# A change to a kernel

A Trainium2 kernel in raw Bass. Each change is traced through the code before it is run; then its result is given, and at the end why.

## The inputs

From the reference program:

~~~python
D_MODEL = 1024
BATCH = 1
SEQ = 256
DEPTH = 2
GRID_W = 64
CTX_LEN = 256
D_SSM = 512
SSM_GROUP = 16
N_SSM_GROUPS = D_SSM // SSM_GROUP
SSM_STATE = 64
D_CONV = 512
CONV_WIDTH = 31
CONV_PAD = CONV_WIDTH // 2
D_MIX = D_SSM + D_CONV
D_IN = D_SSM + 2 * D_CONV
D_FF = 2816
N_EXPERTS = 8
TOP_K = 2
D_FF_EXPERT = 2816
N_MOD = 6
EPS = 1e-6
DT_MIN = 1e-3
DT_MAX = 1e-1
kernel_name = "hybrid_s5_conformer_moe_dit"
~~~

The reference program's inputs, by name, type and shape:

~~~text
x: float32 [1, 256, 1024]
c: float32 [1, 1024]
ctx: float32 [1, 256, 1024]
c_ctx: float32 [1024]
w_ada: float32 [2, 1024, 6144]
b_ada: float32 [2, 6144]
g_pre_mix: float32 [2, 1024]
g_post_mix: float32 [2, 1024]
g_pre_ffn: float32 [2, 1024]
g_post_ffn: float32 [2, 1024]
w_in: float32 [2, 1024, 1536]
ssm_lam_re: float32 [2, 2, 32, 64]
ssm_lam_im: float32 [2, 2, 32, 64]
ssm_log_dt: float32 [2, 2, 32]
ssm_b_re: float32 [2, 2, 32, 64, 16]
ssm_b_im: float32 [2, 2, 32, 64, 16]
ssm_c_re: float32 [2, 2, 32, 16, 64]
ssm_c_im: float32 [2, 2, 32, 16, 64]
ssm_d: float32 [2, 512]
ssm_w_glu: float32 [2, 512, 512]
ssm_b_glu: float32 [2, 512]
conv_w: float32 [2, 31, 512]
conv_b: float32 [2, 512]
conv_ln_g: float32 [2, 512]
conv_ln_b: float32 [2, 512]
w_out: float32 [2, 1024, 1024]
ffn_w_gate: float32 [1, 1024, 2816]
ffn_w_up: float32 [1, 1024, 2816]
ffn_w_down: float32 [1, 2816, 1024]
moe_w_router: float32 [1, 1024, 8]
moe_b_router: float32 [1, 8]
moe_w_gate: float32 [1, 8, 1024, 2816]
moe_w_up: float32 [1, 8, 1024, 2816]
moe_w_down: float32 [1, 8, 2816, 1024]
~~~

## The kernel

This version passes the check below. Parts that the changes do not touch are left out, as marked.

~~~python
from contextlib import ExitStack
import concourse.bass as bass
from concourse import mybir
ALU = mybir.AluOpType
ACT = mybir.ActivationFunctionType
AX_X = mybir.AxisListType.X
F32 = mybir.dt.float32
I32 = mybir.dt.int32
U32 = mybir.dt.uint32
P = 128
HP = 64
TWO_PI = 6.283185307179586
# ... lines 13 to 18 left out
def hybrid_backbone(nc, x, c, ctx_in, c_ctx, w_ada, b_ada, g_pre_mix, g_post_mix, g_pre_ffn, g_post_ffn, w_in,
# ... lines 20 to 22 left out
    _, S, D = x.shape
    T = 2 * S
    L = w_ada.shape[0]
    KC = D // P
# ... lines 27 to 34 left out
    CW = conv_w.shape[1]
    PAD = CW // 2
    FF = ffn_gate.shape[2]
    FN = FF // P
# ... lines 39 to 42 left out
    LAT = slice(S, T)
    ALL = slice(0, T)
    assert (S, D, L, DS, G, NS, GH, FN) == (256, 1024, 2, 512, 32, 64, 16, 22) and FE == FF
    with ExitStack() as stack:
        sems = {}
        def sem(name):
            if name not in sems:
                sems[name] = stack.enter_context(nc.semaphore(name))
            return sems[name]
# ... lines 52 to 61 left out
        ps = stack.enter_context(nc.psum_tensor("ps", [P, 8, 512], F32))
# ... lines 63 to 88 left out
        HALF = (slice(0, S), LAT)
# ... lines 90 to 104 left out
        TP = P // 4
# ... lines 106 to 131 left out
        before = sb("before", [P, P])
# ... lines 133 to 143 left out
        a1 = sb("a1", [P, 2, 64])
# ... lines 145 to 239 left out
        def cols(w, a, b, at=0):
            return at, w.shape[0] // P, b - a, w[:, a:b].rearrange("(k p) n -> p k n", p=P)
        FU = FN // 2
        FH = KC // 2
        Sums = view(0, [2, 4, FH, P], "j s k m")
        one_at = view(4096, [33], "x")
        Tsum = view(15872, [3, FH, 2, P], "n k i t")
        B_of = aT[:].rearrange("p k (h i t) -> p k i h t", i=2, h=2)
        def T_of(n):
            return B_of[:, 0:FH, :, 1, :] if n == 3 else Tsum[:, {1: 0, 2: 1, 4: 2}[n]]
# ... lines 250 to 255 left out
        down_T = {n: v.rearrange("p (k h t) -> p k h t", k=2, h=2) for n, v in
                  ((1, std[:]), (2, rstd[:]), (3, dg[:].rearrange("p a x -> p (a x)")), (4, sg[:, 0, :]))}
        y_half = lambda p, j, s: in_tiles(aT[:, 4 * j + 2 * p:4 * j + 2 * p + 2, :])[:, :, s]
        down_sq = [v.rearrange("p (m h t) -> p m h t", m=2, h=2) for v in
                   (work[:, 17408:17920], work[:, 17920:18432], work[:, 18432:18944], sg[:, 1, :],
                    work[:, 15872:16384], work[:, 16384:16896], work[:, 16896:17408], sg[:, 0, :])]
        h_sq = lambda k, s: by_half(hid[:, k, :])[:, 1 - s]
# ... lines 263 to 274 stand in the diff
            if p == 0:
                return 14 * FU + 7 * g + DOWN.index(n) + 1
            if n in (2, 4):
                return 14 * FU + 12 * NG + (2 if n == 2 else 4)
            return 14 * FU + 7 * NG + 5 * g + DOWN.index(n) + 1
        def down_summed(p, g, j):
            return 8 * FU + 8 * (NG * p + g) + j
        def down_combined(p, j):
            return 14 * FU + 7 * p + j
        def down_copied(p, j):
            return 4 * FU + 6 * p + j
# ... lines 286 to 294 left out
        steps, used, at = [], [], {}
        def add_block(l, u, b):
            at["ada", l, u, b] = len(steps)
            steps.append([(0, 2, NU, w_ada[l, 2 * P * b:2 * P * b + 2 * P, NU * u:NU * u + NU]
                           .rearrange("(k p) n -> p k n", p=P))])
            summed = [i for i in SUMMED if SUMMED[i] == (l, u, b)]
            used.append(("ada_part", summed_before(summed[0] + 1)) if summed else
                        ("ada_done", BLOCKS * UNITS.index((l, u)) + b + 1))
# ... lines 303 to 308 left out
        for l in range(L):
            at["in", l] = len(steps)
            steps += [[cols(w_in[l], 512 * i, 512 * i + 512)] for i in range(3)]
            used += [("u_done", 4 * l + 4), ("vg_done", MC * l + MC), ("vg_done", MC * l + MC)]
# ... lines 313 to 317 left out
            at["glu", l] = len(steps)
            steps += [[cols(w_glu[l], 0, DS)]]
            used += [(f"glu_done{l}", MC)]
            at["out", l] = len(steps)
            steps += [[cols(w_out[l], 512 * i, 512 * i + 512)] for i in range(2)]
            used += [("y_done5", 3 + i) if l else ("y_done1", 4 * i + 4 + KC) for i in range(2)]
            if l == 0:
                add_block(*UNITS[3], 0)
                for i in range(FU):
                    if i - 1 in SUMMED:
                        add_block(*SUMMED[i - 1])
# ... lines 329 to 335 stand in the diff
                        steps.append([(1024 * (2 * h + j), nk, 256, ffn_down[0][P * (FU * h + k0):P * (FU * h + k0 + nk),
                                       512 * j + 256 * p:512 * j + 256 * p + 256].rearrange("(k p) n -> p k n", p=P))
                                      for h in range(2) for j in range(2)])
                        used.append(("ffn_p", 14 * FU + 12 * NG + (1, 3, 4)[s] if p else 14 * FU + 14 * s + 14))
        grouped = {at["glu", l]: w_glu[l] for l in range(L)}
        grouped.update({at["out", l] + i: w_out[l][:, 512 * i:512 * i + 512] for l in range(L) for i in range(2)})
        landed = []
        per_slot = [0, 0, 0]
        for n, s in enumerate(steps):
            per_slot[n % 3] += 16 * (len(s) if n not in grouped else MC + (grouped[n].shape[0] > DS))
            landed.append(per_slot[n % 3])
# ... lines 347 to 350 left out
        def weights(n, i=0):
            a, k, w, _ = steps[n][i]
            return slot(n)[:, a:a + k * w].rearrange("p (k w) -> p k w", k=k)
        def sorted_glu(l):
            return slot(at["glu", l])[:, MC * DS:2 * MC * DS].rearrange("p (k w) -> p k w", k=MC)
# ... lines 356 to 432 left out
        for i in range(NI):
            sizes += [rows_per_block(i) * (FE if tiny(i) else 1024)] * blocks_in(i)
            gate_end.append(len(sizes))
# ... lines 436 to 439 left out
            up_end.append(len(sizes))
            n_parts += parts(i)
            turned.append(n_parts)
# ... lines 443 to 448 left out
        ARENA = KC * T + 4 * SLOT
        cell = 256
        places, after = [], []
        taken = {"arena": [-1] * (ARENA // cell), "norms": [-1], "Sg": [-1]}
        head = KC * T // cell
        for n, size in enumerate(sizes):
# ... lines 455 to 457 left out
            options = [(max(taken["arena"][head:head + need_cells]), 0, "arena")]
            if size == 2 * D:
                options.append((taken["norms"][0], 1, "norms"))
                if n >= LATE_FROM:
                    options.append((taken["Sg"][0], 2, "Sg"))
            prev, _, where = min(options)
            if where == "arena":
                places.append((where, head * cell))
                taken[where][head:head + need_cells] = [n] * need_cells
                head += need_cells
            else:
                places.append((where, 0))
                taken[where][0] = n
            after.append(max(prev, n - NSEM))
# ... lines 472 to 475 left out
        def wblock(n):
            where, at_ = places[n % n_blocks]
# ... lines 478 to 511 left out
        def _(sp):
            def load(n):
# ... lines 514 to 516 left out
                if n in grouped:
                    src = by_group(grouped[n][0:DS], 0)
                    for k in range(MC):
                        sp.dma_start(weights(n)[:, k, :], src[k // 2, k % 2]).then_inc(sem(f"ring_in{n % 3}"), 16)
# ... lines 521 to 524 left out
                for i, (_, _, _, src) in enumerate(steps[n]):
                    sp.dma_start(weights(n, i), src).then_inc(sem(f"ring_in{n % 3}"), 16)
# ... lines 527 to 547 left out
            for n in range(len(steps)):
# ... lines 549 to 556 left out
                if n == at["down"] + 2:
                    sp.wait_ge(sem("ffn_p"), 14 * FU)
                    load_b(1)
            def experts(ph, by_rank):
# ... lines 561 to 563 left out
                def load(n, src, order):
# ... lines 565 to 567 left out
                    if ph == 0 and after[m] < 0 and places[m][0] != "Sg":
                        at_ = places[m][1] if places[m][0] == "arena" else ARENA
                        if at_ < SLOT:
                            sp.wait_ge(sem("glu_done1"), MC)
                        elif at_ < 4 * SLOT:
                            sp.wait_ge(sem("y_done5"), 3 if at_ < 2 * SLOT else 4)
                    if after[m] >= 0:
                        sp.wait_ge(sem("block_used"), ph * n_blocks + after[m] + 1)
# ... lines 576 to 616 left out
        def _(pool):
# ... lines 618 to 644 left out
            pool.wait_ge(sem("ffn_p"), 14 * FU)
# ... lines 646 to 660 left out
        def _(act):
# ... lines 662 to 679 left out
            for k in range(KC):
                act.wait_ge(sem("x_turned"), k + 1)
                act.activation(hT[:, k, :], ps[:, 3 + k % 4, :], ACT.Copy).then_inc(sem("x_copied"), 1)
# ... lines 683 to 689 left out
            def copy_w(l, h, qq, banks):
                n = quarter(l, h, qq)
                for i in range(4):
                    act.wait_ge(sem("w_turned"), 4 * n + i + 1)
                    act.activation(Wst[:, i // 2, i % 2, 4 * qq:4 * qq + 4, :],
                                   ps[:, banks[i], :].rearrange("p (q x) -> p q x", q=4), ACT.Copy).then_inc(sem("w_copied"), 1)
            def spread_b(l, h, qq):
                for i in range(4):
                    d, r_ = i // 2, i % 2
                    b = Bb[:, r_, d, HQ * h + 4 * qq:HQ * h + 4 * qq + 4, :].rearrange("p q (s h) -> p q s h", s=1)
                    act.activation(table(l, h, qq, d)[:, r_].rearrange("p q (s h) -> p q s h", h=GH),
                                   b.broadcast_to([P, 4, CL, GH]), ACT.Copy).then_inc(sem("b_spread"), 1)
            def copy_u(l, i):
# ... lines 703 to 708 left out
                act.activation(dst[HP:P], src[:, 1], ACT.Copy).then_inc(sem(f"u_copied{l}"), 1)
# ... lines 710 to 716 left out
            def exchange(l, m):
                act.wait_ge(sem(f"gated{l}"), MC)
                for a in range(2):
                    to, fr = slice(HP * (1 - a), HP * (1 - a) + HP), slice(HP * a, HP * a + HP)
                    act.activation(exchanged(l, m)[to], apad[fr, m, l:2, PAD:PAD + S], ACT.Copy).then_inc(sem("exchanged"), 1)
# ... lines 722 to 740 left out
            def down_copies(p):
                for j, n in enumerate((1, 5)):
                    act.wait_ge(sem("ffn_p"), down_made(p, n))
                    to = y_half(p, 0, 0) if n == 1 else sq[:, 1, :].rearrange("p (m h t) -> p m h t", m=2, h=2)
                    act.activation(to, down_product(n), ACT.Copy).then_inc(sem("ffn_t"), 1)
            def down_square(p, j):
                h, s, done = ((0, 1, 3), (1, 1, 5), (0, 0, 6), (1, 0, 7))[j]
                act.wait_ge(sem("ffn_c"), down_combined(p, done))
                act.activation(down_sq[4 * p + j], y_half(p, h, s), ACT.Square, scale=D ** -0.5).then_inc(sem("ffn_t"), 1)
            def down_root(s, n):
                i = 5 + 2 * (1 - s) + n
                act.wait_ge(sem("stream_sum"), i)
                act.activation(std[:, HALF[s]], ps[:, 7 if s else 3, HALF[n]], ACT.Sqrt, bias=eps_t[:, 0:1]).then_inc(sem("stream_std"), 1)
# ... lines 754 to 783 left out
            def mixed_square(s, k):
                cs = HALF[s]
                act.wait_ge(*(sem("y_copied1"), KC * s + k + 1) if k < KC - 1 else (sem("y_done1"), KC * s + KC))
                act.activation(mixed_sq[:, k, cs], yE[:, k, cs] if k < KC - 1 else ps[:, k % 4, cs], ACT.Square, scale=D ** -0.5)\
                    .then_inc(sem("mixed_sq"), 1)
            def mixed_root(s):
                act.wait_ge(sem("stream_sum"), 2 * s + 1)
                act.activation(std[:, HALF[s]], ps[:, 6, HALF[s]], ACT.Sqrt, bias=eps_t[:, 0:1]).then_inc(sem("stream_std"), 1)
# ... lines 792 to 796 left out
            def added_root(s):
                act.wait_ge(sem("stream_sum"), 2 * s + 2)
                act.activation(std[:, HALF[s]], ps[:, 5 - s, 0:S], ACT.Sqrt, bias=eps_t[:, 0:1]).then_inc(sem("stream_std"), 1)
# ... lines 800 to 842 left out
            def copy_tokens(i0, i1):
                if i0 == 0:
                    act.wait_ge(sem("k_in1"), 16 * 15 * 4)
                for i in range(i0, i1):
# ... lines 847 to 849 left out
                    act.activation(to, ps[:, 2 + i % 3, :], ACT.Copy).then_inc(sem("htok_copied"), 1)
            def token_norm(tt, made, ready, src, total, total_e, to):
                for h in range(2):
# ... lines 853 to 855 left out
                    act.wait_ge(sem("tok_norm"), made + 1 + 2 * h)
# ... lines 857 to 881 left out
            for l in range(L):
# ... lines 883 to 886 left out
                def copy_t1(i):
# ... lines 888 to 890 left out
                    act.activation(T1[:, :, i, :], ps[:, i, :].rearrange("p (g h) -> p g h", h=GH), ACT.Copy).then_inc(sem("t1_copied"), 1)
                def copy_x(h):
                    for i in range(4):
# ... lines 894 to 901 left out
                        act.activation(o, src, ACT.Copy).then_inc(sem("x_states"), 1)
                def copy_r(h, qq, banks):
                    n = 4 * l + 2 * h + qq
                    for i in range(4):
                        act.wait_ge(sem("r_done"), 4 * n + (4 if n == 4 else 2 * (i // 2) + 2))
                        act.activation(R_of[qq][:, i // 2, i % 2], ps[:, banks[i], :].rearrange("p (q x) -> p q x", q=4),
                                       ACT.Copy).then_inc(sem("r_copied"), 1)
                def copy_yt(h, b):
                    act.wait_ge(sem("y_chunks"), 2 * (2 * l + h) + b + 1)
                    n = 2 if l else 4
                    act.activation(yt.rearrange("p t (q h) -> p q t h", h=GH)[:, n * b:n * b + n],
                                   ps[:, b, 0:P * n].rearrange("p (q t h) -> p q t h", q=n, h=GH), ACT.Copy)\
# ... lines 914 to 996 left out
                if l:
                    copy_tokens(3, 6)
                    act.wait_ge(sem("router_mm"), 1)
                    act.activation(crow, ps[0:1, 7, 0:NE], ACT.Copy).then_inc(sem("crow_copied"), 1)
# ... lines 1001 to 1012 left out
                    act.activation(root_tick[:], eps_t[:], ACT.Sqrt)
                    for tt in range(2):
                        token_norms(tt)
                else:
                    mixed_norms()
                    for b in range(2 * FU):
                        if b >= 2:
# ... lines 1020 to 1026 stand in the diff
                                act.activation(sg[:, i, :], sg[:, i, :], ACT.Silu).then_inc(sem("ffn_silu"), 1)
                    down_norms(lambda: copy_half(0))
            act.wait_ge(sem("top2"), 1)
            act.activation(gw[:, :, 1:2], gw[:, :, 0:1], ACT.Exp).then_inc(sem("gate_exp"), 1)
            def experts(ph):
                b0, t0, i0, p0 = ph * n_blocks, ph * n_parts, ph * NI, ph * NH
                def tokens_in(k, slots, src):
                    return act.activation(xg[:, k, slots], src, ACT.Identity, scale=amp[:, 1, 2, k, 1:2],
                                          bias=modT[:, 1, 3 * KC + k, 1:2])
                for k in range(KC):
                    act.wait_ge(sem("gathered"), 2 * KC * ph + 4 * (k // 4) + 4)
                    at_ = (HP + TP) * (k % 4)
                    tokens_in(k, FIRST, ps[:, 4 - 2 * (k // 4), at_:at_ + HP + TP]).then_inc(sem("moved"), 1)
                if ph == 0:
                    act.wait_ge(sem("gain_rows"), 1)
                    act.activation(arow.rearrange("p (b n) -> p b n", b=2), ps[:, 6:8, :], ACT.Copy).then_inc(sem("arow_copied"), 1)
# ... lines 1043 to 1046 left out
                def copy_gates():
                    for i in range(4):
                        act.wait_ge(sem("gates_turned"), 4 * ph + i + 1)
                        act.activation(Gt[:, 4 * (i // 2):4 * (i // 2) + 4, P * (i % 2):P * (i % 2) + P],
                                       ps[:, G_BANK[i % 2], :].rearrange("p (r s) -> p r s", r=4), ACT.Copy).then_inc(sem("moved"), 1)
                def copy_turned(i, j):
# ... lines 1053 to 1057 left out
                    act.activation(to[:, :, 0:rows],
                                   ps[:, 4, 0:P * nt].rearrange("p (t s) -> p t s", t=nt)[:, :, 0:rows],
                                   ACT.Copy).then_inc(sem("h_copied"), 1)
                def copy_y(p):
# ... lines 1062 to 1065 left out
                    if r < NW:
                        for g in range(2):
                            act.activation(yH[:, 512 * g:512 * g + 512], ps[:, 5 + g, :], ACT.Copy).then_inc(sem(f"y_ready{g}"), 1)
                        return
                    for q in range(2):
                        act.activation(yX[TP * (r - NW):TP * (r - NW) + TP, 256 * q:256 * q + 256],
                                       ps[TP * q:TP * q + TP, 6, 0:256], ACT.Copy)
                    for g in range(2):
                        act.activation(yH[HP * g:HP * g + HP, 512 * g:512 * g + 512], ps[HP * g:HP * g + HP, 5, :], ACT.Copy)\
                            .then_inc(sem(f"y_ready{g}"), 1)
                def copy_alone():
                    act.wait_ge(sem("block_used"), b0 + down_end[NI - 1])
                    act.wait_ge(sem("spread"), SPREADS * ph + 4 * (NH - 1))
                    for g in range(2):
                        for q in (2 * g, 2 * g + 1):
                            act.activation(yX[TP * (LAST - NW):TP * (LAST - NW) + TP, 256 * q:256 * q + 256],
                                           ps[TP * q:TP * q + TP, 6, 0:256], ACT.Copy)
                        act.activation(yD[HP * g:HP * g + HP, 512 * g:512 * g + 512], ps[HP * g:HP * g + HP, 5, :], ACT.Copy)\
                            .then_inc(sem(f"y_ready{g}"), 1)
                for i in range(NI):
# ... lines 1086 to 1094 left out
                    for rows, at_, to, n in hidden(i):
                        last = act.activation(hs[rows, to:to + n], ps[rows, 0:2, :].rearrange("p b n -> p (b n)")[:, at_:at_ + n],
# ... lines 1097 to 1107 left out
                for q in range(2):
                    last = act.activation(yX[P - TP:P, 256 * q:256 * q + 256], ps[TP * q:TP * q + TP, 7, 0:256], ACT.Copy)
# ... lines 1110 to 1131 left out
        def _(pe):
            def mm(o, lhs, rhs, start=True, stop=True):
                return pe.matmul(o, lhs, rhs, start=start, stop=stop)
# ... lines 1135 to 1236 left out
            def project_tokens(w_at, lhs, ready):
                for tt in range(2):
                    tok = slice(S + P * tt, S + P * tt + P)
                    for h in range(2):
# ... lines 1241 to 1244 left out
                        w = weights(w_at + h)
                        for j, k in enumerate((*range(MC, KC), *range(MC))):
# ... lines 1247 to 1253 left out
                            last = mm(ps[:, 4 + 2 * tt + h, :], lhs(k, tok), w[:, k, :], j == 0, j == KC - 1)
# ... lines 1255 to 1257 left out
            def modulation(n, b, bank):
# ... lines 1259 to 1261 left out
                else:
                    step_in(n)
                    w = weights(n)
                w = w.rearrange("p k (m j r) -> p k j m r", j=4, r=32)
                for i in range(2):
                    for j in range(4):
                        last = mm(ps[32 * j:32 * j + 32, bank, :], sc[:, 2 * b + i, :], w[:, i, j],
                                  b == 0 and i == 0, b == BLOCKS - 1 and i == 1)
                last.then_inc(sem("ada_done"), 1)
            def summed_modulation(bank, blocks, count):
                pe.wait_ge(sem("ada_part"), summed_before(blocks[-1] + 1))
                for s in streams_of(SUMMED[blocks[-1]][1]):
                    v = mod_sum[s].rearrange("p a i (m j r) -> p j (a i) m r", j=4, r=32)
                    for j in range(4):
                        last = mm(ps[32 * j:32 * j + 32, bank, :], one_at[:, 1 - s:33 - s], v[:, j],
# ... lines 1277 to 1279 left out
            modulation(at["ada", 0, 0, 0], 0, 7)
            norm()
            for b in range(1, BLOCKS):
                modulation(at["ada", 0, 0, b] if b < BLOCKS - 1 else None, b, 7)
# ... lines 1284 to 1288 left out
            def conv(l, m, k0=0, k1=CW):
# ... lines 1290 to 1295 left out
                for s in range(k0, k1):
# ... lines 1297 to 1309 left out
                    if s in placed.get((l, m), ()):
                        layer, u, b = placed[l, m][s]
                        modulation(at["ada", layer, u, b], b, ADA_BANK[layer, u])
            def mixed_sum(s):
                cs = HALF[s]
# ... lines 1315 to 1318 left out
            def added_sum(s):
                for k in range(KC):
                    pe.wait_ge(sem("added_sq"), KC * s + k + 1)
                    last = mm(ps[:, 5 - s, 0:S], ones[:], added_sq[:, k, HALF[s]], k == 0, k == KC - 1)
                last.then_inc(sem("stream_sum"), 1)
            def project_streams(rhs, ready):
                w_at = at["out", 0]
                for s in range(2):
                    for m in range(KC):
                        if s == 0 and m % 4 == 0:
                            step_in(w_at + m // 4)
                        if s or m >= 4:
                            pe.wait_ge(sem("y_copied1"), KC * s + m - 3)
                        w = weights(w_at + m // 4)
                        for j, k in enumerate((*range(MC, KC), *range(MC))):
                            if s == 0 and m == 0:
                                ready(k)
                            last = mm(ps[:, m % 4, HALF[s]], w[:, k, P * (m % 4):P * (m % 4) + P], rhs(k, HALF[s]), j == 0, j == KC - 1)
                        last.then_inc(sem("y_done1"), 1)
                        if s and m == 0:
                            mixed_sum(0)
                        if s and m == 4:
# ... lines 1341 to 1371 stand in the diff
                    make(b, 6, lambda k: s2[:, k, :], lambda k: T_of(2)[:, k])
                    make(b, 3, lambda k: s4[:, k, :], lambda k: B_of[:, FH + k, :, 1, :])
                    make(b, 7, lambda k: s3[:, k, :], lambda k: T_of(3)[:, k])
                    make(b, 4, lambda k: a2[:, FH + k, :], lambda k: T_of(4)[:, k])
                    if b == 2 * BLOCKS:
                        summed_modulation(7, range(1, BLOCKS), BLOCKS - 1)
                    if b == 2 * (SECOND + BLOCKS):
                        pe.wait_ge(sem("mod"), 4)
                        summed_modulation(7, range(SECOND, SECOND + BLOCKS), BLOCKS)
            def down_sum(s):
                o = ps[:, 7 if s else 3, HALF[0]].rearrange("p (h t) -> p h t", h=2)
# ... lines 1383 to 1385 left out
                pe.wait_ge(sem("ffn_t"), down_copied(1, 4 if s else 6))
# ... lines 1387 to 1389 left out
            def next_sum(s, k):
                pe.wait_ge(sem("added_sq"), KC * (3 - s) + k + 1)
                last = mm(ps[:, 7 if s else 3, HALF[1]].rearrange("p (h t) -> p h t", h=2), ones[:], h_sq(k, s), k == 0, k == KC - 1)
                if k == KC - 1:
                    last.then_inc(sem("stream_sum"), 1)
            def strassen_down():
                def bank_free(p, n):
                    if n in (1, 5):
                        pe.wait_ge(sem("ffn_t"), down_copied(0, (n + 3) // 4) if p else 4 * FU - 1 + n // 5)
                    else:
                        pe.wait_ge(sem("ffn_c"), down_combined(0, {6: 1, 3: 2, 7: 4, 2: 6, 4: 7}[n]) if p else
                                   14 * FU - 7 + {2: 1, 6: 2, 3: 3, 7: 5, 4: 7}[n])
                def part(n, k, m, lhs, rhs):
                    return mm(down_product(n)[:, m], lhs, rhs, k == 0 and m == 0, k == FU - 1 and m == 1)
                def blocks(p, s):
                    a11, a21, a12, a22 = [weights(at["down"] + 3 * p + s, i) for i in range(4)]
                    return a11, a12, a21, a22
                for p in range(2):
                    for g, (s, k0, nk) in enumerate(GROUPS):
                        if g == 0 or GROUPS[g - 1][0] != s:
                            step_in(at["down"] + 3 * p + s)
                        a11, a12, a21, a22 = blocks(p, s)
                        r0 = k0 - ROWS[s][0]
                        def make(n, lhs, rhs):
                            if g == 0:
                                bank_free(p, n)
                            for i in range(nk):
                                for m in range(2):
                                    last = part(n, k0 + i, m, lhs(i)[:, P * m:P * m + P], rhs(i))
                            last.then_inc(sem("ffn_p"), 1)
# ... lines 1420 to 1427 left out
                        make(3, lambda i: inner[:, 3, i, :], lambda i: by_half(hid[:, FU + k0 + i, :])[:, 1])
                        pe.wait_ge(sem("ffn_s"), down_summed(p, g, 7))
                        make(7, lambda i: inner[:, 2, i, :], lambda i: down_T[3][:, i])
                        if p == 0:
                            make(2, lambda i: a12[:, r0 + i, :], lambda i: by_half(hid[:, FU + k0 + i, :])[:, 0])
# ... lines 1433 to 1436 left out
                def second(s, between=lambda k: None):
                    a12, (r0, n) = blocks(1, s)[1], ROWS[s]
                    for k in range(r0, r0 + n):
                        for m in range(2):
                            last = part(2, k, m, a12[:, k - r0, P * m:P * m + P], by_half(hid[:, FU + k, :])[:, 0])
                        if k == FU - 1:
                            last.then_inc(sem("ffn_p"), 1)
                        between(k)
                def fourth(s):
# ... lines 1446 to 1449 left out
                    last.then_inc(sem("ffn_p"), 1)
# ... lines 1451 to 1464 left out
            for l in range(L):
                lat = LAT if l else ALL
                n0 = 4 * l
                n_in = at["in", l]
                def project_u(i):
                    w = weights(n_in)
# ... lines 1471 to 1475 left out
                def project_half(i, between=lambda k: None):
                    w, half, pair_ = weights(n_in), 1 - i // 2, i % 2
# ... lines 1478 to 1499 left out
                def project_vg(m, parts=(0, 1)):
                    for i in parts:
# ... lines 1502 to 1504 left out
                        w = weights(n_in + 1 + i)
# ... lines 1506 to 1566 left out
                def over_tiles(name, count, bank):
                    pe.wait_ge(sem(name), count)
                    mm(ps[:, bank, lat], ones[:], rstd[:, lat]).then_inc(sem("ln_sum"), 1)
# ... lines 1570 to 1687 left out
            def experts(ph):
# ... lines 1689 to 1698 left out
                for k in range(KC):
                    at_ = (HP + TP) * (k % 4)
# ... lines 1701 to 1738 left out
                def project_in(n, i, bank, between):
                    r, w = items[i][0], width(i)
                    def last_slots(n, d):
                        lhs = [xg[:, 2 * d + j, SLOT0[r] + HP:SLOT0[r + 1]] for j in range(2)]
# ... lines 1743 to 1747 left out
                    if tiny(i):
                        for k in range(KC):
# ... lines 1750 to 1753 left out
                            lhs = xg[:, k, SLOT0[r]:SLOT0[r + 1]]
                            for c in range(NC):
                                for g in range(CHUNK[c][1] // 256):
                                    at_ = 1024 * c + 256 * g
# ... lines 1758 to 1763 left out
                    for d in range(KC // 2):
# ... lines 1765 to 1768 left out
                        for j in range(2):
                            k = 2 * d + j
                            if heavy(i):
                                lhs = xg[:, k, P * r:P * r + P]
# ... lines 1773 to 1780 left out
                            else:
                                lhs = xg[:, k, SLOT0[r]:SLOT0[r] + HP]
# ... lines 1783 to 1792 left out
                def project_out(n, i, at=0, to=None, between=lambda d: None):
# ... lines 1794 to 1806 left out
                    for d in range(at, to or blocks):
                        pe.wait_ge(block_in(n), landed_at(n))
                        b = wblock(n)
                        for j in range(2):
# ... lines 1811 to 1819 left out
                            for g in range(2):
# ... lines 1821 to 1826 left out
                                else:
                                    at_ = HP * (1 - g)
# ... lines 1829 to 1903 left out
        def _(dve):
# ... lines 1905 to 1934 left out
            for l in range(L):
                for b, k in ((1, 0), (2, 1)):
                    src = ps[:, b, 256 * (b - 1):256 * (b - 1) + MC * L * CW].rearrange("p (m k) -> p m k", m=MC)
                    taken = slice(l * CW + k, (l + 1) * CW, 2)
                    dve.tensor_copy(cwT[:, 0:MT + 1 - k, taken], src[:, 0:MT + 1 - k, taken]).then_inc(sem("par"), 1)
# ... lines 1940 to 2143 left out
            def down_norm(s, n):
                dve.wait_ge(sem("stream_std"), 5 + 2 * (1 - s) + n)
# ... lines 2146 to 2166 left out
            def mixed_copy(s, m):
# ... lines 2168 to 2171 left out
                dve.tensor_copy(yE[:, m, cs], ps[:, m % 4, cs]).then_inc(sem("y_copied1"), 1)
# ... lines 2173 to 2182 left out
            def stream_norm(n, s):
                dve.wait_ge(sem("stream_std"), 2 * s + n)
                link(dve.reciprocal(rstd[:, HALF[s]], std[:, HALF[s]]))
            def mixed_add(s, k0, k1):
                cs, scaled = HALF[s], []
                dve.wait_ge(sem("y_copied1"), KC * s + KC)
# ... lines 2189 to 2201 left out
            def recur(l, h, within=None, after=None):
# ... lines 2203 to 2257 left out
                for d in range(2):
                    for r in range(2):
                        for i in range(2):
                            g = gpre[:, d, r if i == 0 else 1 - r].rearrange("p q (i b) -> p q i b", i=1)[:, :, :, bs].broadcast_to(shape)
                            k = aw[:, i, l, d, qs].rearrange("p q (i b) -> p q i b", b=1).broadcast_to(shape)
                            made = mark(tt_(prods[2 * r + i], g, k, ALU.mult))
# ... lines 2264 to 2276 left out
            for l in range(L):
# ... lines 2278 to 2322 left out
                def own_taps(k0, k1):
                    if k0 == 0:
                        dve.wait_ge(sem(f"gated{l}"), MC)
                    for k in range(k0, k1):
                        w = cwT[:, MT, l * CW + k:l * CW + k + 1]
                        for i in range(2) if l == 0 else (1 - k % 2,):
# ... lines 2329 to 2338 left out
                            tapped.append(mark(ins))
                    if k1 == CW:
                        if l:
                            need(tapped[-1])
                            tapped.append(mark(tt_(aT[:, MC + MT, LAT], aT[:, MC + MT, LAT], aT[:, 2, 0:S], ALU.add)))
# ... lines 2344 to 2347 left out
                def after():
# ... lines 2349 to 2354 left out
                recur(l, 1, within=within, after=after)
# ... lines 2356 to 2388 left out
                if l:
# ... lines 2390 to 2396 left out
                    def new_tokens(tt, made):
# ... lines 2398 to 2400 left out
                        need(made)
# ... lines 2402 to 2436 left out
                else:
# ... lines 2438 to 2456 left out
                    def weight_sums(b):
                        n, j = at["ffn", b // 2], b % 2
                        if j == 0:
                            dve.wait_ge(sem(f"ring_in{n % 3}"), landed[n])
                        if b >= 2:
                            dve.wait_ge(sem("ffn_p"), made(b - 2, 7))
                        a11, a12 = [weights(n, 2 * j)[:, FH * h:FH * h + FH, :] for h in range(2)]
                        a21, a22 = [weights(n, 2 * j + 1)[:, FH * h:FH * h + FH, :] for h in range(2)]
                        o = [Sums[:, j, i] for i in range(4)]
                        tt_(o[0], a21, a22, ALU.add).then_inc(sem("ffn_s"), 1)
                        tt_(o[2], a11, a21, ALU.subtract).then_inc(sem("ffn_s"), 1)
                        dve.wait_ge(sem("ffn_s"), 4 * b + 1)
                        tt_(o[1], o[0], a11, ALU.subtract).then_inc(sem("ffn_s"), 1)
                        dve.wait_ge(sem("ffn_s"), 4 * b + 3)
                        tt_(o[3], a12, o[1], ALU.subtract).then_inc(sem("ffn_s"), 1)
                    def combine(b, out, a, of, after=0, product_of=None):
                        if product_of:
                            dve.wait_ge(sem("ffn_p"), made(b, product_of))
                        if after:
                            dve.wait_ge(sem("ffn_c"), 7 * b + after)
                        tt_(out, a, of, ALU.add).then_inc(sem("ffn_c"), 1)
                    def down_blocks(p, g):
                        s, k0, nk = GROUPS[g]
                        n, r0 = at["down"] + 3 * p + s, k0 - ROWS[s][0]
                        a11, a21, a12, a22 = [weights(n, i)[:, r0:r0 + nk, :] for i in range(4)]
                        b11, b21 = [in_tiles(hid[:, FU * h + k0:FU * h + k0 + nk, :])[:, :, 0] for h in range(2)]
                        b12, b22 = [in_tiles(hid[:, FU * h + k0:FU * h + k0 + nk, :])[:, :, 1] for h in range(2)]
                        return n, nk, (a11, a12, a21, a22), (b11, b12, b21, b22)
                    def buffer_free(p, g, n):
                        if p or g:
                            dve.wait_ge(sem("ffn_p"), down_made(p, n, g - 1) if g else down_made(0, n))
# ... lines 2488 to 2525 left out
                    def combine_down(p, j):
                        y11, y12, y21, y22 = y_half(p, 0, 0), y_half(p, 0, 1), y_half(p, 1, 0), y_half(p, 1, 1)
                        sum1, p5 = [sq[:, i, :].rearrange("p (m h t) -> p m h t", m=2, h=2) for i in range(2)]
                        out, a, of, product_of, copied, after = (
                            (sum1, down_product(6), y11, 6, 1, 0), (y12, down_product(3), p5, 3, 2, 0), (y12, y12, sum1, 0, 0, 2),
                            (sum1, down_product(7), sum1, 7, 0, 3), (y22, p5, sum1, 0, 0, 4),
                            (y11, down_product(2), y11, 2, 0, 0), (y21, down_product(4), sum1, 4, 0, 4))[j - 1]
                        if product_of:
                            dve.wait_ge(sem("ffn_p"), down_made(p, product_of))
                        if copied:
                            dve.wait_ge(sem("ffn_t"), down_copied(p, copied))
                        if after:
                            dve.wait_ge(sem("ffn_c"), down_combined(p, after))
                        tt_(out, a, of, ALU.add).then_inc(sem("ffn_c"), 1)
                    def add_squares(p, s):
                        j = 0 if s else 2
                        dve.wait_ge(sem("ffn_t"), down_copied(p, 3 + j if p else 4 + j))
# ... lines 2543 to 2550 left out
                    first, second = [[B_of[:, FH * j:FH * j + FH, :, h, :] for h in range(2)] for j in range(2)]
                    dve.wait_ge(sem("a_ready2"), KC + FH)
# ... lines 2553 to 2560 left out
                    def weigh(i, first, last):
                        l, u, blk = SUMMED[i]
                        n, before_ = at["ada", l, u, blk], summed_before(i)
                        again = pieces(i) // 2
                        if first == 0:
# ... lines 2566 to 2569 left out
                            if i == SECOND:
                                dve.wait_ge(sem("ada_done"), BLOCKS * (UNITS.index((1, 0)) + 1))
                        for x in range(first, last):
                            k, s, q = x // again, streams_of(u)[x % again // 4], x % 4
                            o = mod_sum[s][:, q]
                            w = weights(n)[:, k, 512 * q:512 * q + 512].rearrange("p (i t) -> p i t", i=2)
# ... lines 2576 to 2581 left out
                    for b in range(2 * FU):
# ... lines 2583 to 2586 left out
                        if b + 1 < 2 * FU:
# ... lines 2588 to 2594 left out
                            modulate(1, 0, 7, rowsT)
                        if b == 2 * (SECOND + BLOCKS) + 2:
                            modulate(1, 1, 7, rowsT)
                        if i and j == 0:
                            dve.wait_ge(sem("hid_ready"), 2 * i)
                        first, second = (hid[:, i, :], hid[:, FU + i, :]) if j else (sg[:, 0, :], sg[:, 1, :])
                        c11, c12 = [by_half(first)[:, :, h] for h in range(2)]
# ... lines 2602 to 2626 stand in the diff
                            tt_(second, second, sg[:, 1, :], ALU.mult).then_inc(sem("hid_ready"), 1)
                        if late_part:
                            weigh(i, 2, 5)
                        if full_part:
                            weigh(i, 13 if two else 7, pieces(i))
                    dve.wait_ge(sem("hid_ready"), FN)
                    fourth_sum(0, 0)
# ... lines 2634 to 2856 left out
def kernel(**inputs):
# ... lines 2858 to 2863 left out
    for name in _INS:
        a = _np.ascontiguousarray(inputs[name])
        arrays[f"in_{name}_dram"] = a
        args.append(nc.dram_tensor(f"in_{name}_dram", a.shape, _mybir.dt.from_np(a.dtype), kind="ExternalInput").ap())
    for i, (shape, dtype) in enumerate(_OUTS):
        dt = _mybir.dt.from_np(_np.dtype(dtype))
        args.append(nc.dram_tensor(f"out_{i}_dram", shape, dt, kind="ExternalOutput").ap())
# ... lines 2871 to 2874 left out
~~~

## The check

Each version is built for the chip and then run in the instruction-level simulator with its race detector on. The run must end, and the outputs must be finite and agree with the reference within bounds. A version can fail by a data race, a semaphore race, a deadlock, NaN or inf, wrong values, a read of memory that it has not written, or a refusal by the build. The simulator fills memory that was never written with NaN and refuses most reads of bytes that still belong to an earlier tile. The race detector takes semaphore waits and drains, with what follows from them, as order. Queue order serves between TensorE's matmuls and transposes, except in the row-tile case below; on another engine it does not order a compute instruction's write after an earlier compute instruction's read, whatever the distance. It also counts as data races, when nothing orders them, two engines on one PSUM bank and 32-partition quadrant, reads included; two matmuls from different row tiles of one tiling mode into one bank and quadrant; and two Pool instructions in which different Q7 cores both read or both write the same 16 partitions, the cores being counted from each operand's start partition. A wait on an engine's compute instruction covers its earlier compute instructions. Most reads of SBUF or PSUM bytes last written under another tensor's name are refused, padding included.

## Change 1, to the kernel above

~~~diff
--- before.py
+++ after.py
@@ -263,12 +263,19 @@
         tok = lambda s, h: slice(S * h + P * s, S * h + P * s + P)
         PRODUCTS = (1, 2, 5, 6, 3, 7, 4)
         DOWN = (1, 5, 6, 3, 7, 2, 4)
-        def product(n):
-            return ps[:, PRODUCTS.index(n), 0:256].rearrange("p (i t) -> p i t", i=2)
+        EARLY = 3
+        def product(b, n):
+            bank, cols = PRODUCTS.index(n), HALF[0]
+            if bank < 2 and 0 < b < EARLY:
+                bank, cols = bank + 2 * b - 2, HALF[1]
+            return ps[:, bank, cols].rearrange("p (i t) -> p i t", i=2)
         def carried(b, n):
             return sq[:, b % 2, 256 * n:256 * n + 256].rearrange("p (i t) -> p i t", i=2)
         def made(b, n):
-            return 7 * b + PRODUCTS.index(n) + 1
+            at_ = PRODUCTS.index(n)
+            if b < EARLY:
+                return 2 * b + at_ + 1 if at_ < 2 else 2 * EARLY + 5 * b + at_ - 1
+            return 7 * b + at_ + 1
         def down_product(n):
             return ps[:, PRODUCTS.index(n), :].rearrange("p (m h t) -> p m h t", m=2, h=2)
         def down_made(p, n, g=NG - 1):
@@ -329,7 +336,7 @@
                     at["ffn", i] = len(steps)
                     steps.append([cols(w, FF // 2 * h + P * i, FF // 2 * h + P * i + P, 2048 * j + 1024 * h)
                                   for j, w in enumerate((ffn_gate[0], ffn_up[0])) for h in range(2)])
-                    used.append(("ffn_p", 14 * i + 14))
+                    used.append(("ffn_p", made(2 * i + 1, PRODUCTS[-1])))
                 at["down"] = len(steps)
                 for p in range(2):
                     for s, (k0, nk) in enumerate(ROWS):
@@ -1020,7 +1027,7 @@
                             act.wait_ge(sem("ffn_c"), 7 * b - 7)
                         for i, n in enumerate((1, 5)):
                             act.wait_ge(sem("ffn_p"), made(b, n))
-                            act.activation(carried(b, i), product(n), ACT.Copy).then_inc(sem("ffn_t"), 1)
+                            act.activation(carried(b, i), product(b, n), ACT.Copy).then_inc(sem("ffn_t"), 1)
                         if b % 2 == 0:
                             for i, n in enumerate((4, 7)):
                                 act.wait_ge(sem("ffn_c"), 7 * b + n)
@@ -1341,31 +1348,38 @@
                             added_sum(0)
             def strassen_in():
                 def make(b, n, lhs, rhs):
-                    if b == 0 and n < 3:
-                        pe.wait_ge(sem("y_copied1"), KC + (5 if n == 1 else 6))
+                    if b < EARLY and n < 3:
+                        pe.wait_ge(sem("y_copied1"), KC + 4 + n + 2 * max(b - 1, 0))
                     if b == 0 and n == 3:
                         pe.wait_ge(sem("stream_std"), 4)
                     if b == 0 and n >= 4:
                         pe.wait_ge(sem("ffn_tokens"), {5: 1, 6: 2, 7: 3, 4: 4}[n])
-                    if b:
+                    if b >= EARLY or b and n >= 3:
                         taken = {2: 1, 6: 2, 3: 3, 7: 5, 4: 7}
                         pe.wait_ge(*(sem("ffn_c"), 7 * b - 7 + taken[n]) if n in taken else
                                    (sem("ffn_t"), 2 * b - 2 + (1, 5).index(n) + 1))
                     for k in range(FH):
                         if b == 0 and n <= 2:
                             pe.wait_ge(sem("a_ready2"), (k if n == 1 else FH + k) + 1)
-                        last = mm(product(n), lhs(k), rhs(k), k == 0, k == FH - 1)
+                        last = mm(product(b, n), lhs(k), rhs(k), k == 0, k == FH - 1)
                     last.then_inc(sem("ffn_p"), 1)
-                for b in range(2 * FU):
+                def first_products(b):
                     i, j = b // 2, b % 2
                     if j == 0:
                         step_in(at["ffn", i])
-                    a1, a2 = weights(at["ffn", i], 2 * j), weights(at["ffn", i], 2 * j + 1)
-                    s1, s2, s3, s4 = [Sums[:, j, n] for n in range(4)]
+                    a1 = weights(at["ffn", i], 2 * j)
                     make(b, 1, lambda k: a1[:, k, :], lambda k: B_of[:, k, :, 0, :])
                     make(b, 2, lambda k: a1[:, FH + k, :], lambda k: B_of[:, FH + k, :, 0, :])
-                    if b == 0:
-                        added_sum(1)
+                first_products(0)
+                added_sum(1)
+                for b in range(1, EARLY):
+                    first_products(b)
+                for b in range(2 * FU):
+                    i, j = b // 2, b % 2
+                    if b >= EARLY:
+                        first_products(b)
+                    a2 = weights(at["ffn", i], 2 * j + 1)
+                    s1, s2, s3, s4 = [Sums[:, j, n] for n in range(4)]
                     pe.wait_ge(sem("ffn_s"), 4 * b + 1)
                     make(b, 5, lambda k: s1[:, k, :], lambda k: T_of(1)[:, k])
                     pe.wait_ge(sem("ffn_s"), 4 * b + 4)
@@ -2602,25 +2616,25 @@
                         c21, c22 = [by_half(second)[:, :, h] for h in range(2)]
                         sum1, p5 = carried(b, 0), carried(b, 1)
                         dve.wait_ge(sem("ffn_t"), 2 * b + 1)
-                        combine(b, c11, product(2), sum1, product_of=2)
+                        combine(b, c11, product(b, 2), sum1, product_of=2)
                         if full_part:
                             weigh(i, 5, 9 if two else 7)
-                        combine(b, sum1, product(6), sum1, after=1, product_of=6)
+                        combine(b, sum1, product(b, 6), sum1, after=1, product_of=6)
                         if two:
                             weigh(i, 9, 11)
                         dve.wait_ge(sem("ffn_t"), 2 * b + 2)
-                        combine(b, c12, product(3), p5, product_of=3)
+                        combine(b, c12, product(b, 3), p5, product_of=3)
                         combine(b, c12, c12, sum1, after=3)
                         if late_part:
                             weigh(i, 0, 2)
                         if two:
                             weigh(i, 11, 13)
-                        combine(b, sum1, product(7), sum1, after=4, product_of=7)
+                        combine(b, sum1, product(b, 7), sum1, after=4, product_of=7)
                         if j:
                             dve.wait_ge(sem("ffn_silu"), 2 * i + 1)
                             tt_(first, first, sg[:, 0, :], ALU.mult).then_inc(sem("hid_ready"), 1)
                         combine(b, c22, p5, sum1, after=5)
-                        combine(b, c21, product(4), sum1, product_of=4)
+                        combine(b, c21, product(b, 4), sum1, product_of=4)
                         if j:
                             dve.wait_ge(sem("ffn_silu"), 2 * i + 2)
                             dve.wait_ge(sem("ffn_c"), 7 * b + 7)
~~~

### Trace

1. Hunks in order.
   - `product(b, n)` gains a block index. For products 1 and 2 with 0 < b < 3 it changes the PSUM bank and takes columns `HALF[1]`.
   - `made` is renumbered for the `ffn_p` semaphore.
   - The `used` entry of a feed-forward weight step now calls `made(2 * i + 1, PRODUCTS[-1])`.
   - The ScalarE copy reads `product(b, n)`.
   - On TensorE, `make` changes its waits (`y_copied1`, `ffn_c`, `ffn_t`). The first products of blocks 0, 1 and 2 are issued up front, with `added_sum(1)` after block 0's.
   - The VectorE combines read `product(b, n)`.

2. Places of the products. `PRODUCTS = (1, 2, 5, 6, 3, 7, 4)` gives product 1 bank 0, product 2 bank 1, 5 bank 2, 6 bank 3, 3 bank 4, 7 bank 5 and 4 bank 6. S is 256, so `HALF[0]` is 0:256 and `HALF[1]` is 256:512.
   - b=0: product 1 in bank 0, product 2 in bank 1, columns 0:256.
   - b=1: bank + 2 - 2, so again banks 0 and 1, columns 256:512.
   - b=2: bank + 4 - 2, so banks 2 and 3, columns 256:512.
   - b=3 on: banks 0 and 1, columns 0:256.
   All bytes are distinct while live, and each tile is 256 fp32, inside one bank.

3. Does the new `made` match the issue order? Issue is 1,2 of b=0, then of b=1, then of b=2 (counts 1 to 6), then five products for each of b=0, 1 and 2.
   - made(0,1)=1, made(1,1)=3, made(2,2)=6.
   - made(0,5)=6+0+2-1=7 and made(0,4)=11.
   - made(1,5)=12, made(1,4)=16, made(2,4)=21.
   - made(3,1)=22, the next increment. The last block, b=21, gives made(21,4)=147+7=154=14*11, which the down phase uses as `14 * FU`.
   The numbering is exact.

4. Slot release. Step 0 of ffn is released at made(1,4)=16, after all products of blocks 0 and 1. Step 1 is released at made(3,4)=28, and block 2's early products (counts 5 and 6) fall before it. Does the early `step_in(at["ffn", 1])` need ffn 0 released? With three slots and at most one ada block printed between steps (`if i - 1 in SUMMED`), ffn 1 lies within two steps of ffn 0 and so in another slot. Lines 329 to 335 are shown in the diff, and no cycle appears.

5. Overwriting the projection results. Stream 1's outputs sit at `ps[:, m % 4, HALF[1]]`, and m=4..7 occupy banks 0..3.
   - Block 0: product 1 waits 8+4+1=13, product 2 waits 14.
   - Block 1: 13 and 14 again, for banks 0 and 1.
   - Block 2: 15 and 16, for banks 2 and 3.
   `y_copied1` 13 to 16 are the copies of m=4..7, so VectorE's reads are covered. ScalarE also reads bank 3 in `mixed_square(1, 7)`. That feeds the sum chain ending in `added_sum(1)`, which TensorE issues ahead of block 2's products and which waits `added_sq` up to 16. The residual depends on left-out norm lines, but the chain of sum, root and square is what the printed functions show.

6. `has_written`. The b=1 group in bank 0 starts with start=True, which clears the bits of the whole 2 KiB bank but not the data (the Trainium skill, PSUM page). Block 0's group in bank 0 already issued its last matmul, so nothing accumulates afterwards. Block 0's product 5 likewise opens bank 2 after b=2's product 1 closed. Values are intact on the TensorE side.

7. Who reads bank 0 while block 1 writes it? ScalarE at b=0 runs `act.wait_ge(sem("ffn_p"), made(b, n))` with made(0,1)=1, then `act.activation(carried(b, i), product(b, n), ACT.Copy)`, which reads bank 0 columns 0:256. TensorE's sequence is product 1 of b=0 (count 1), product 2 (count 2), `added_sum(1)`, then `make(1, 1)` into bank 0 columns 256:512.
   - `if b < EARLY and n < 3` waits `y_copied1` >= 13.
   - `if b >= EARLY or b and n >= 3` is False for b=1, n=1, so the old wait on `ffn_t` >= 1 is gone.
   - `b == 0 and n <= 2` is False, so there is no `a_ready2` wait.
   - b=1 has j=1, so there is no `step_in`.
   Does `added_sum(1)` supply the order? It waits for `added_sq`, produced before the copy in ScalarE's program, since `mixed_norms()` precedes the block loop. It therefore proves nothing about the later copy. In the other direction, the copy waits only count 1, while `make(1, 1)` raises count 3. The two accesses are unordered, on the same bank and all four quadrants. The columns differ, yet the PSUM page of the Trainium skill says a collision is per bank × quadrant, disjoint columns included.

8. The same for bank 1. VectorE's `combine(0, c11, product(0, 2), ...)` waits `ffn_t` >= 1 and `ffn_p` >= 2 and reads bank 1 columns 0:256. `make(1, 2)` writes bank 1 columns 256:512 with only `y_copied1` >= 14. The former `ffn_c` >= 1 wait is skipped. It is unordered too.

9. Middle trip, bank 2. ScalarE copies product(2,1) from bank 2 columns 256:512 after `ffn_c` >= 7 and `ffn_p` >= 5. TensorE's `make(2, 5)` writes bank 2 columns 0:256 after `ffn_t` >= 2*2-2+1+1=4, which is the copy of product(1,5), and `ffn_s` >= 9. Copy number 5 of `ffn_t` is the read in question, so a wait for 4 does not cover it. Bank 3 repeats this: VectorE reads product(2,2) after `ffn_t` >= 5, and `make(2, 6)` waits only `ffn_c` >= 9, i.e. block 1's combine 2.

10. Return to b=3. `make(3, 1)` waits `ffn_t` >= 5, the copy of product(2,1). ScalarE issues that after block 1's copies, so all earlier reads of bank 0 are covered. `make(3, 2)` waits `ffn_c` >= 15, the combine of product(2,2), so bank 1 is safe from there.

11. Weighing. Counts, addresses and values hold, and no cycle was found. The first fault met is step 7: TensorE writes bank 0 for block 1 while ScalarE's copy of block 0's product 1 from bank 0 has no ordering with it. Steps 8 and 9 add VectorE on bank 1 and both engines on banks 2 and 3. Some `mixed_norms` lines are left out, but they would have to wait on an `ffn_p` count above 2 to close step 7, and they could not close step 9. The forecast is a PSUM bank conflict reported as a data race.

Verdict before the run: it fails with a data race (chance of passing: 4 in 100).

### Result

The version failed with a data race.

~~~text
PsumBankConflict: PSUM bank conflict (core 0): Activation READ(ps) and the earlier PE WRITE(ps) both use PSUM bank 0, partitions 0-31, and nothing orders them: the earlier instruction is PE instruction #1156 and engine Activation is only synchronized with PE instructions through #1152.
Prior Instruction I-6237 :  PE Matmult out=[dt.float32@ps_set+256:[[4096, 128], [1, 256]]] in=[dt.float32@arena_set+17920:[[20480, 128], [1, 256]], dt.float32@arena_set+2432:[[20480, 128], [1, 128]]] start_tensor_calc=False stop_tensor_calc=True tile_size=(128, 128) tile_position=(0, 0)  update:S[ffn_p]++1
Current Instruction I-3598 : ACT Activation wait:S[ffn_p]>=1 out=[dt.float32@norms_set:[[2048, 128], [1, 256]]] in=[dt.float32@ps_set:[[4096, 128], [1, 256]], 0, 1, 0] func=ActivationFunctionType.Copy  update:S[ffn_t]++1
~~~

## Trying a fix

Step 7 found it: `ps_set+256` is block 1's product 1 in bank 0; the copy waits `ffn_p` >= 1. #1152 fits the end of `added_sum(1)`, four matmuls before #1156. Steps 8 and 9 name the same slip in banks 1, 2 and 3, mended here too.

~~~diff
--- before.py
+++ after.py
@@ -1027,5 +1027,5 @@
                             act.wait_ge(sem("ffn_c"), 7 * b - 7)
                         for i, n in enumerate((1, 5)):
-                            act.wait_ge(sem("ffn_p"), made(b, n))
+                            act.wait_ge(sem("ffn_p"), made((b or 1) if n == 1 else b, n))
                             act.activation(carried(b, i), product(b, n), ACT.Copy).then_inc(sem("ffn_t"), 1)
                         if b % 2 == 0:
@@ -1359,4 +1359,6 @@
                         pe.wait_ge(*(sem("ffn_c"), 7 * b - 7 + taken[n]) if n in taken else
                                    (sem("ffn_t"), 2 * b - 2 + (1, 5).index(n) + 1))
+                    if b == EARLY - 1 and n in (5, 6):
+                        pe.wait_ge(*(sem("ffn_t"), 2 * b + 1) if n == 5 else (sem("ffn_c"), 7 * b + 1))
                     for k in range(FH):
                         if b == 0 and n <= 2:
@@ -2486,5 +2488,5 @@
                     def combine(b, out, a, of, after=0, product_of=None):
                         if product_of:
-                            dve.wait_ge(sem("ffn_p"), made(b, product_of))
+                            dve.wait_ge(sem("ffn_p"), made((b or 1) if product_of == 2 else b, product_of))
                         if after:
                             dve.wait_ge(sem("ffn_c"), 7 * b + after)
~~~

Block 0's reads now wait for counts 3 and 4, when banks 0 and 1 hold both blocks' products. Block 2's products 5 and 6 wait for `ffn_t` 5 and `ffn_c` 15, the reads of banks 2 and 3. Those reads need only counts up to 16, all issued earlier, so no cycle shows. Left-out waits in VectorE's loop or a hidden second fault remain the risk. Chance of passing: 86 in 100.

The patched version passed the check.

The pass confirms that the four waits together close the conflicts in banks 0 to 3; the patched version was not run on a chip, and none of the three hunks was tested alone. It cures the fault: all six early products stay hoisted. It gives up two overlaps: block 0's first reads wait for block 1's pair, and block 2's products 5 and 6 wait for the reads of its own early pair.

## Why change 1 failed

The rule comes from the statement of the check: two engines on one PSUM bank and 32-partition quadrant race where nothing orders them, reads and disjoint columns included.

Before the change, each product had a bank to itself, and `make` waited from block 1 on for the previous block's read of it through `ffn_t` or `ffn_c`.

A chip can be harmed: the PSUM page measures `PSUM_COLLISION` and mostly wrong read data when such accesses overlap. Whether they overlap here was not tried on a chip.

The trace in hindsight. The forecast was right, and step 7 decided it. The recounts hold: made(1,1)=3, made(3,1)=22, made(21,4)=154, and in step 9 a wait for 4 against copy number 5. The faults of steps 8 and 9 were not reported; the patched version orders both, and its pass fits them without testing either alone. That pass also shows no deadlock over the slots of step 4 and no race at step 5's bank 3, which had rested on left-out lines. Step 11 allowed for unseen `mixed_norms` lines; the message shows that ScalarE's order behind TensorE ends at #1152, so they do not cover #1156. Step 1 is too wide: for b = 1 only the columns change, as step 2 has it, and the bank moves for b = 2 alone. Step 7's word that ScalarE's program produces `added_sq` rests on left-out lines. Step 9's "waits only" is too strong: `make(2, 6)` also follows a wait for `ffn_s` >= 12, block 2's weight sums, whose place before VectorE's read of bank 3 rests on left-out lines.

To carry over. When matmuls are hoisted ahead of earlier blocks' PSUM reads, check every access of another engine to the same bank and quadrant against the new write, even at disjoint columns: a wait on the reader's own product does not cover a later product in that bank.
